# A change to a kernel

A Trainium2 kernel in raw Bass. Each change is traced through the code before it is run; then its result is given, and at the end why.

## The inputs

From the reference program:

~~~python
D_MODEL = 1024
BATCH = 1
SEQ = 256
DEPTH = 2
D_MLSTM = D_MODEL
N_MLSTM_HEADS = 4
MLSTM_HEAD_DIM = D_MLSTM // N_MLSTM_HEADS
D_CONV = D_MODEL
N_CONV_GROUPS = 8
D_MIX = D_MLSTM + D_CONV
D_IN_PROJ = 2 * D_MLSTM + 2 * D_CONV
MLSTM_CONV_K = 4
CONFORMER_CONV_K = 31
CHUNK = 128
D_FF = 4 * D_MODEL
N_ADA = 6
EPS = 1e-6
DEPTH_2 = 1
MEM_LEN = 256
RMS_EPS = 1e-6
NEG_INF = -1e30
FORCE = 1e6
POOL_WINDOWS = (2, 4, 8, 16)
POOL_GROUPS = len(POOL_WINDOWS)
POOL_GROUP_DIM = D_MODEL // 8
POOL_WIDTH = POOL_GROUPS * POOL_GROUP_DIM
NSA_HEADS = 16
NSA_KV_HEADS = 4
NSA_GROUP = NSA_HEADS // NSA_KV_HEADS
HEAD_DIM = 64
NSA_WIDTH = NSA_HEADS * HEAD_DIM
KV_WIDTH = NSA_KV_HEADS * HEAD_DIM
CMP_LEN = 32
CMP_STRIDE = 16
SEL_BLOCK = 64
N_SELECT = 16
WINDOW = 512
NSA_Q_BLOCK = 64
X_HEADS = 4
X_HEAD_DIM = 128
X_WIDTH = X_HEADS * X_HEAD_DIM
N_BUCKETS = 32
MAX_DISTANCE = 128
PEER_HEADS = 8
N_KEYS = 128
N_EXPERTS = N_KEYS * N_KEYS
PEER_QDIM = 256
PEER_HALF = PEER_QDIM // 2
def setup_inputs(seed=0):
    out = dict(first_inputs(seed))
    for name, value in second_inputs(seed + 1).items():
        if name != "x":
            out[name + "_2"] = value
    return out
def setup_inputs(seed=0):
    import zlib
    import numpy as np
    out = dict(_drawn_inputs(seed))
    spreads = {}
    factors = {'b_conv_m': 5.224,
     'g_mh': 3.716,
     'b_dw': 3.966,
     'g_cn': 2.967,
     'b_cn': 8.0,
     'pe_k_2': 64.0,
     'g_mem_2': 8.0,
     'g_ffn_2': 5.874,
     'rel_bias_2': 3.061,
     'pool_scale_2': 3.895}
    for name, (base, spread) in spreads.items():
        noise = np.random.default_rng([zlib.crc32(name.encode()), seed]).standard_normal(out[name].shape)
        drawn = base * np.exp(spread * noise) if base else spread * noise
        out[name] = __import__('jax').numpy.asarray(drawn.astype(out[name].dtype))
    for name, factor in factors.items():
        out[name] = (out[name] * factor).astype(out[name].dtype)
    return out
~~~

## The kernel

This version passes the check below. Parts that the changes do not touch are left out, as marked.

~~~python
from contextlib import ExitStack
import concourse.bass as bass
import numpy as np
from concourse import mybir
ALU = mybir.AluOpType
ACT = mybir.ActivationFunctionType
AX = mybir.AxisListType
F32 = mybir.dt.float32
U32 = mybir.dt.uint32
P = 128
T = 256
D = 1024
CT = D // P
DEPTH = 2
# ... lines 15 to 21 left out
SLOT = 2048
RING = 4
ADA_TILES = 48
ADA_FIRST = 16
# ... lines 26 to 28 left out
W_IN_ORDER = [8, 12, 9, 13, 10, 14, 0, 1, 2, 3, 11, 15, 4, 5, 6, 7]
B_ADA, G_PRE_MIX, G_PRE_MLP, G_POST_MIX, G_POST_MLP = 0, 48, 56, 64, 72
B_CONV_M, G_MH, B_DW, G_CN, B_CN = 80, 88, 96, 104, 112
W_DW, W_CONV = 120, 368
NPC = 400
NH, G, R, HD = 16, 4, 4, 64
N_BUCKETS = 32
CMP_LEN, CMP_STRIDE = 32, 16
NCMP = (T - CMP_LEN) // CMP_STRIDE + 1
# ... lines 38 to 54 left out
G_MIX2, G_MEM2, POOL_SC2 = 0, 8, 16
UNITS = [(g, s) for g in range(G) for s in range(2)] + [("x", 0), ("x", 1)]
FILL = [["pool0", "pool1"], ["gm0", "gm1"], ["gm2", "gm3"], ["gm4", "gm5"], ["gm6", "gm7"], ["gm8", "gm9"],
        ["mix", "gm10", "gm11"], ["pool_out0", "pool_out1"], ["nsa_out0", "nsa_out1"], ["nsa_out2", "nsa_out3"]]
def weight_jobs():
    jobs = []
    for l in range(DEPTH):
# ... lines 62 to 80 stand in the diff
        jobs += [(j, 2, 0) for j in names if j != "mix"]
    jobs += [(f"x_out{j}", 2, 0) for j in range(2)]
    jobs += [(f"peer_q{j}", 2, 0) for j in range(1, PH - 3)]
    return jobs
# ... lines 85 to 161 left out
def build_program(nc, a, out):
    ctx = ExitStack()
    with ctx:
        def sb(name, shape, dt=F32):
            return ctx.enter_context(nc.sbuf_tensor(name, shape, dt))
        ring = sb("ring", [P, RING, SLOT])
# ... lines 168 to 184 left out
        def piece(lo, n):
            return region[:, lo:lo + n]
# ... lines 187 to 191 left out
        merged = piece(10240, 2048).rearrange("p (c t) -> p c t", t=T)
        q2T = piece(12288, 2048).rearrange("p (c t) -> p c t", t=T)
        cmpT = piece(14336, 1024).rearrange("p (m c t) -> p m c t", m=2, t=T)
        oxT = piece(14336, 1024).rearrange("p (c t) -> p c t", t=T)
        k2T = [piece(lo, 1024).rearrange("p (g t) -> p g t", t=T) for lo in (15360, 14336)]
# ... lines 197 to 211 stand in the diff
        qpT = piece(0, 4096).rearrange("p (c t) -> p c t", t=T)
        subT = piece(30720, 2048).rearrange("p (c t) -> p c t", t=P)
        s_sb = piece(0, 4096).rearrange("p (b c t) -> p b c t", b=PH, t=P)
        h_tok = piece(8192, 2048).rearrange("p (s d) -> p s d", s=2)
# ... lines 216 to 219 left out
        uv = [piece(lo, 2 * D) for lo in (4096, 6144, 14336, 16384, 18432, 22528, 12288, 20480, 24576, 10240, 26624)]
        uv += [xT[:, :, :].rearrange("p c t -> p (c t)")]
        FREE = 6
        eq = piece(28672, 1024)
# ... lines 224 to 229 stand in the diff
        wvT = tmp[:, :, :]
        y = hT
# ... lines 232 to 246 left out
        ident = sb("ident", [P, P])
        ones = sb("ones", [P, P])
        eps_col = sb("eps_col", [P, 1])
# ... lines 250 to 271 left out
        pc2 = sb("pc2", [P, 20])
# ... lines 273 to 284 left out
        mstat = sb("mstat", [P, 2, 2])
# ... lines 286 to 291 left out
        half = small_piece(256, 64).bitcast(U32).rearrange("p (c k) -> p c k", c=2)
        half_f = small_piece(320, 64).rearrange("p (c k) -> p c k", c=2)
        part = small_piece(384, 64).rearrange("p (c k) -> p c k", c=2)
# ... lines 295 to 302 left out
        bias_dram = nc.dram_tensor("bias_dram", (P, NH, 512), F32, kind="Internal").ap()
        pj = [ctx.enter_context(nc.psum_tensor(f"pj{i}", [P, 2, T], F32)) for i in range(2)]
        st = ctx.enter_context(nc.psum_tensor("st", [P, CT, T], F32))
        ms = [ctx.enter_context(nc.psum_tensor(f"ms{i}", [P, 2, T], F32)) for i in range(2)]
        sems = {}
        def sem(name):
            if name not in sems:
                sems[name] = ctx.enter_context(nc.semaphore(name))
            return sems[name]
        ring_full = [sem(f"ring_full{i}") for i in range(RING)]
        jobs = weight_jobs()
        job_at = {j: n for n, j in enumerate(jobs)}
        full_at = []
# ... lines 316 to 322 stand in the diff
        GATE_BANK = banks
        banks += 1
        for (g, s), names in zip(UNITS, FILL):
            for k, name in enumerate(names):
# ... lines 327 to 340 left out
        def _(sp):
            sp.dma_start(c_act, a["c"].partition_broadcast(P)).then_inc(sem("c_in"), 16)
            n = 0
            for what in EARLY:
                if what == "x":
                    sp.dma_start(xT[:, :, :], a["x_cols"]).then_inc(sem("x_in"), 16)
                elif what == "cols":
                    sp.dma_start(pc[:, :, :], a["cols"]).then_inc(sem("params_in"), 16)
                elif what == "ring":
                    sp.dma_start(ring[:, n, :], a["ring_w"][n]).then_inc(ring_full[n], 16)
                    n += 1
# ... lines 352 to 357 stand in the diff
                if l:
                    sp.wait_ge(sem("head_done"), H * l)
                sp.dma_start(wqkv[:, :, :, :], a["wqkv"][l]).then_inc(sem("wqkv_in"), 16)
                sp.dma_start(wg[:, :, :], a["wg"][l]).then_inc(sem("wg_in"), 16)
                if l:
                    sp.wait_ge(sem("x_spread"), 2 * l)
                else:
                    sp.wait_ge(sem("x_summed"), 2)
                sp.dma_start(wvT, a["wvT"][l].rearrange("p (c d) -> p c d", d=DH)).then_inc(sem("wg_in"), 16)
                sp.dma_start(bg[0:2 * H, :], a["b_gates"][l].rearrange("(g o) -> g o", o=1)).then_inc(sem("wg_in"), 16)
            for n, (name, l, j) in enumerate(jobs):
                if n >= RING:
                    sp.wait_ge(sem("slot_used"), n - RING + 1)
                    sp.dma_start(ring[:, n % RING, :], a["ring_w"][n]).then_inc(ring_full[n % RING], 16)
                if name == "w_in" and j == 3:
# ... lines 373 to 379 stand in the diff
                elif name == "x_out1":
# ... lines 381 to 386 stand in the diff
                sp.dma_start(out[0, P * s:P * s + P, lo:hi], h_tok[:, s, lo:hi]).then_inc(sem("out_done"), 16)
            sp.wait_ge(sem("out_done"), 48)
        @block.gpsimd
        def _(pool):
            nc.gpsimd.memset(ident[:, :], 0.0).then_inc(sem("pool_c"), 1)
# ... lines 392 to 428 left out
            for n in range((DEPTH * ADA_TILES - ADA_FIRST) // 2):
# ... lines 430 to 437 stand in the diff
            pool.wait_ge(sem("mix_ready"), DEPTH * CT)
# ... lines 439 to 443 left out
            for s in range(2):
                n = P * (s + 1)
                src = bass.AP(tensor=bias_dram.tensor, offset=255 - P * s, ap=[[NH * 512 - 1, P], [512, NH], [1, n]])
                pool.dma_start(bias[s], src).then_inc(sem("toeplitz_in"), 16)
            pool.wait_ge(sem("memT_ready"), 1)
            pool.dma_start(rc, a["rcount"].partition_broadcast(P)).then_inc(sem("pool_in"), 16)
            pool.wait_ge(sem("x_ready"), 2 * DEPTH * CT)
# ... lines 451 to 453 left out
            pool.dma_start(g_ffn, a["g_ffn_2"].partition_broadcast(P)).then_inc(sem("g_ffn_in"), 16)
# ... lines 455 to 478 left out
        def _(pe):
            bank = 0
            emptied = {"proj_drained": 0, "merge_drained": 0}
            emptied_at = []
            def take_bank(by="proj_drained", other=False):
                nonlocal bank
                if bank >= 2 and not other:
                    pe.wait_ge(sem(emptied_at[bank - 2][0]), emptied_at[bank - 2][1])
                emptied[by] += 1
                emptied_at.append((by, emptied[by]))
                bank += 1
                return pj[(bank - 1) % 2]
            def ring_slot(job):
                n = job_at[job]
                pe.wait_ge(ring_full[n % RING], full_at[n])
                return ring[:, n % RING, :]
# ... lines 495 to 506 left out
                nc.tensor.matmul(ms[1][:, 0, :], ones[:, :], x_diag, start=True, stop=True).then_inc(sem("x_spread"), 1)
# ... lines 508 to 541 stand in the diff
                i = nc.tensor.matmul(ms[1][:, 0, :], ones[:, :], tmp[:, c, :], start=(c == 0), stop=(c == CT - 1))
            i.then_inc(sem("x_summed"), 1)
# ... lines 544 to 547 left out
            def wide_tile(job, m, b):
# ... lines 549 to 551 left out
                if m == 1:
                    i.then_inc(sem("slot_used"), 1)
            def wide(name, l, js, first_wait=None):
                if first_wait is not None:
                    banks = [take_bank(), take_bank()]
# ... lines 557 to 563 left out
                                i.then_inc(sem("slot_used"), 1)
# ... lines 565 to 569 left out
            def wide_first(js):
                banks = [take_bank(), take_bank()]
                def step(n, k):
# ... lines 573 to 575 left out
                    if k == CT - 1:
                        i.then_inc(sem("slot_used"), 1)
# ... lines 578 to 583 left out
                        step(1, late)
            for l in range(DEPTH):
# ... lines 586 to 591 stand in the diff
                    if c == 0:
                        pe.wait_ge(sem("wg_in"), 48 * (l + 1))
# ... lines 594 to 600 left out
                drained = bank
# ... lines 602 to 612 left out
                for hp in range(2):
                    for s in range(2):
                        if s == 0:
                            pe.wait_ge(sem("proj_drained"), drained - 2 * (1 - hp))
# ... lines 617 to 623 left out
                for n, j in enumerate(W_IN_ORDER[10:12]):
                    b = take_bank()
                    for m in range(2):
                        wide_tile(("w_in", l, j), m, b)
# ... lines 628 to 633 stand in the diff
                pe.wait_ge(sem("proj_drained"), bank)
                pe.wait_ge(sem("wvg_kept"), l + 1)
                for m, src in enumerate((U, qT, kT)):
# ... lines 637 to 645 left out
                i.then_inc(sem("fg_moved"), 1)
                if l:
# ... lines 648 to 655 stand in the diff
                pe.wait_ge(sem("m_ready"), l + 1)
                for s in range(2):
                    i = nc.tensor.transpose(ms[0][:, 0, H * s:H * s + H], lrow[:, 2, P * s:P * s + P], ident[0:H, 0:H])
                i.then_inc(sem("r_turned"), 1)
                nc.tensor.matmul(st[0:64, 5, :], rows_at, lrow[:, 1, :], start=True, stop=True).then_inc(sem("r_turned"), 1)
# ... lines 661 to 712 left out
                group_sums(1)
                head_var(3).then_inc(sem("var_made"), 1)
# ... lines 715 to 732 stand in the diff
                        if j == 0 and half:
                            pe.wait_ge(sem("mix_ready"), CT * l + k - 7)
# ... lines 735 to 737 left out
                    if half:
                        i.then_inc(sem("slot_used"), 1)
# ... lines 740 to 747 left out
                    q = c // 2
                    i = nc.tensor.matmul(ms[0][32 * q:32 * q + 32, 0, :], to_rows(c % 2), tmp[:, c, :], start=(c % 2 == 0), stop=(c % 2 == 1))
# ... lines 750 to 755 stand in the diff
                    at = 2 * (c % 4) + c // 4
                    q = 32 * (at // 2)
                    i = nc.tensor.matmul(st[:, at, :], row_of(q, at % 2, 32), vwide[q:q + 32, :], start=True, stop=True)
                    if at % 2:
                        i.then_inc(sem("gn_spread"), 1)
                for j in range(8):
                    if j < len(begun):
                        b = begun[j]
                    else:
# ... lines 765 to 781 stand in the diff
                                         start=True, stop=True).then_inc(sem("mem_turned"), 1)
                    if j % 2 == 0:
                        b = take_bank()
                    if j == 1:
                        pe.wait_ge(sem("proj_drained"), hidden)
                    for k in range(16):
# ... lines 788 to 794 stand in the diff
                w = second_slot(name).rearrange("p (k n) -> p k n", k=k_tiles)
                b = take_bank(by)
                for n, m in enumerate(tiles):
                    for k in range(k_tiles):
                        i = nc.tensor.matmul(b[:, n, :], w[:, k, P * m:P * m + P], src[:, k, :], start=(k == 0), stop=(k == k_tiles - 1))
                if last:
                    i.then_inc(sem("slot_used"), 1)
                else:
                    i.then_inc(sem("half_slot"), 1)
            def tokens(name, src):
# ... lines 805 to 809 left out
                i.then_inc(sem("slot_used"), 1)
# ... lines 811 to 817 left out
                        i.then_inc(sem("slot_used"), 1)
# ... lines 819 to 824 left out
                i.then_inc(sem("slot_used"), 1)
# ... lines 826 to 842 left out
                        i.then_inc(sem("slot_used"), 1)
# ... lines 844 to 854 left out
                    pe.wait_ge(sem("scores_kept"), u)
# ... lines 856 to 875 left out
            pe.wait_ge(sem("vx_kept"), 1)
# ... lines 877 to 884 left out
                pe.wait_ge(sem("scores_kept"), 8 + 2 * (1 - s))
# ... lines 886 to 1004 left out
                    pe.wait_ge(sem("late_in"), 64)
# ... lines 1006 to 1012 left out
                    i.then_inc(sem("slot_used"), 1)
# ... lines 1014 to 1044 left out
        def _(act):
            steps = 0
            def link(i):
                nonlocal steps
                steps += 1
                i.then_inc(sem("act_step"), 1)
                act.wait_ge(sem("act_step"), steps)
            norms = 0
            bank = 0
# ... lines 1054 to 1060 left out
            def norm_pair(n):
                act.wait_ge(sem("sums_kept"), n + 1)
                nc.scalar.activation(y_inv, y_sum, ACT.Sqrt, bias=eps_col[:, 0:1], scale=1.0 / D).then_inc(sem("y_std"), 1)
                act.wait_ge(sem("y_inv_ready"), n + 1)
                for s in range(2):
                    i = nc.scalar.activation(y_diag[:, P * s:P * s + P], ident[:, :], ACT.Copy, scale=y_inv[:, s:s + 1])
                i.then_inc(sem("y_diag_ready"), 1)
                std_x()
# ... lines 1069 to 1078 left out
            def drain(dst, func, n=2, job=None, other=None):
                nonlocal bank, qkv
                if job:
                    act.wait_ge(sem("slot_used"), job_at[job] + 1)
                else:
                    qkv += 1
                    act.wait_ge(sem("qkv_made"), qkv)
                i = nc.scalar.activation(dst, (other or pj[bank % 2])[:, 0:n, :], func)
                i.then_inc(sem("proj_drained"), 1)
                bank += 1
                return i
            h_tiles = 0
            def finish_h(l, shift):
                nonlocal h_tiles
                for c in range(CT):
                    h_tiles += 1
                    act.wait_ge(sem("h_scaled"), h_tiles)
                    nc.scalar.activation(hT[:, c, :], hT[:, c, :], ACT.Identity, bias=modc[:, l, shift + c:shift + c + 1]).then_inc(sem("h_ready"), 1)
            def drain_y(l, which, c, job, other=None):
                nonlocal bank
                n = 2 * l + which - 2
                act.wait_ge(sem("slot_used"), job_at[job] + 1)
                src = (other or pj[bank % 2])[:, 0, :]
                nc.scalar.activation(y[:, c, :], src, ACT.Copy, scale=mod_scale[:, l, which, c:c + 1]).then_inc(sem("y_kept"), 1)
                if c > 1:
                    act.wait_ge(sem("y_summed"), CT * n + c)
                nc.scalar.activation(y_sq if c else y_acc, src, ACT.Square).then_inc(sem("proj_drained"), 1)
                bank += 1
                act.wait_ge(sem("y_kept"), CT * n + c + 1)
                nc.scalar.activation(yg_sq if c else yg_acc, y[:, c, :], ACT.Square).then_inc(sem("y_squared"), 1)
# ... lines 1109 to 1124 stand in the diff
                        act.wait_ge(sem("qkv_made"), qkv)
                        for h in (2 * hp, 2 * hp + 1):
                            i = nc.scalar.activation(vtok[:, s, DH * h:DH * h + DH], pj[bank % 2][:, h % 2, :], ACT.Identity, accum_out=v_mean[:, H * s + h:H * s + h + 1])
                        i.then_inc(sem("proj_drained"), 1)
                        bank += 1
                drain_u(l, W_IN_ORDER[10:11])
                act.wait_ge(sem("proj_drained"), bank)
# ... lines 1132 to 1135 left out
                for h in range(H):
                    act.wait_ge(sem("conv_m_ready"), H * l + h + 1)
                    nc.scalar.activation(xc[:, 2 * h:2 * h + 2, :], xc[:, 2 * h:2 * h + 2, :], ACT.Silu).then_inc(sem("xc_ready"), 1)
                    if h == 1:
                        drain_u(l, W_IN_ORDER[11:12])
                        act.wait_ge(sem("wvg_made"), l + 1)
                        nc.scalar.copy(wvg, ms[0][:, 0, 0:64]).then_inc(sem("wvg_kept"), 1)
                    if h:
                        drain(qT[:, 2 * h - 2:2 * h, :], ACT.Copy)
                drain(qT[:, 6:8, :], ACT.Copy)
                for h in range(H):
                    drain(kT[:, 2 * h:2 * h + 2, :], ACT.Copy)
                act.wait_ge(sem("gates_made"), l + 1)
                nc.scalar.activation(gates[:, :], ms[0][:, 0, :], ACT.Identity, bias=bg[:, 0:1]).then_inc(sem("gates_kept"), 1)
                act.wait_ge(sem("qkv_made"), 12 * (l + 1))
                act.wait_ge(sem("fg_moved"), l + 1)
                link(nc.scalar.activation(fgr[:, 0, :], ms[0][0:H, 1, :], ACT.Copy))
                link(nc.scalar.activation(fgr[:, 1, :], fgr[:, 0, :], ACT.Abs))
                link(nc.scalar.activation(fgr[:, 1, :], fgr[:, 1, :], ACT.Exp, scale=-1.0))
# ... lines 1155 to 1161 stand in the diff
                nc.scalar.activation(en_rows, st[0:64, 5, :], ACT.Exp, scale=-1.0)
                for h in range(H):
# ... lines 1164 to 1168 left out
                    nc.scalar.activation(qT[:, 2 * h:2 * h + 2, :], st[:, 6:8, :], ACT.Square).then_inc(sem("hm_squared"), 1)
                    if h < 3:
                        drain_u(l, [5 + h])
# ... lines 1172 to 1179 stand in the diff
                act.wait_ge(sem("var_made"), 2 * l + 2)
                nc.scalar.activation(vwide[:, :], ms[0][:, 0, :], ACT.Sqrt, bias=eps_col[:, 0:1], scale=1.0 / P).then_inc(sem("var_std"), 1)
                for c in range(CT):
                    if c % 2 == 0:
                        act.wait_ge(sem("gn_scaled"), 4 * l + c // 2 + 1)
                    nc.scalar.activation(U[:, 16 + c, :], U[:, 16 + c, :], ACT.Silu, bias=pc[:, l, B_CN + c:B_CN + c + 1],
                                         scale=pc[:, l, G_CN + c:G_CN + c + 1]).then_inc(sem("mix_ready"), 1)
                for c in range(CT):
                    if c == 0:
                        act.wait_ge(sem("mod_kept"), 2 if l == 0 else 5)
# ... lines 1190 to 1197 stand in the diff
                    link(nc.scalar.activation(link_dst, pj[bank % 2][:, :, :], ACT.Relu))
                    nc.scalar.activation(link_dst, link_dst, ACT.Square).then_inc(sem("proj_drained"), 1)
                    bank += 1
# ... lines 1201 to 1217 stand in the diff
                norm_pair(2 * l + 1)
            def drain2(dst, name, func=ACT.Copy, shape=None):
                nonlocal bank
                act.wait_ge(sem("slot_used"), job_at[(name, 2, 0)] + 1)
                src = pj[bank_of()][:, :, :]
                if shape:
                    src = src.rearrange("p a t -> p (a t)")
                bank += 1
                return nc.scalar.activation(dst, src, func).then_inc(sem("proj_drained"), 1)
# ... lines 1227 to 1229 left out
            def keep_keys(m, name):
                nonlocal bank
                act.wait_ge(sem("slot_used"), job_at[(name, 2, 0)] + 1)
                for hf in range(2):
                    lo = HD * hf
# ... lines 1235 to 1240 stand in the diff
            act.wait_ge(sem("proj_drained"), bank)
# ... lines 1242 to 1258 left out
            nc.scalar.copy(cmpv[:, :, :].rearrange("p g c -> p (g c)"), ms[0][:, 0, 32:32 + 2 * NCMP]).then_inc(sem("cmp_kept"), 1)
            drain2(qxT[:, 0:2, :], "qx0")
            act.wait_ge(sem("bgate_made"), 1)
            nc.scalar.activation(bgate[:, :, :].rearrange("p s n -> p (s n)"), pj[bank_of()][:, 0, 0:96], ACT.Sigmoid).then_inc(sem("proj_drained"), 1)
# ... lines 1263 to 1278 left out
                        i.then_inc(sem("proj_drained"), 1)
                        bank += 1
                    act.wait_ge(sem("proj_drained"), bank)
# ... lines 1282 to 1290 left out
                        act.wait_ge(sem("proj_drained"), bank)
# ... lines 1292 to 1308 left out
            for u, (g, s) in enumerate(UNITS):
# ... lines 1310 to 1316 left out
                for m in range(1 if g == "x" else 2):
                    for j in range(2 if g == "x" else s + 1):
                        turned += 1
                        act.wait_ge(sem("turned"), turned)
                        dst = probsT[:, m, j].rearrange("p r t -> p (r t)")
# ... lines 1322 to 1324 left out
                        nc.scalar.copy(dst, pj[bank_of()][:, :, :].rearrange("p a t -> p (a t)")).then_inc(sem("proj_drained"), 1)
                        bank += 1
                act.wait_ge(sem("spare_kept"), u + 1)
                act.wait_ge(sem("proj_drained"), bank)
# ... lines 1329 to 1339 left out
                i.then_inc(sem("proj_drained"), 1)
                bank += 1
                act.wait_ge(sem("proj_drained"), bank)
# ... lines 1343 to 1348 left out
                act.wait_ge(sem("slot_used"), job_at[("peer_q1", 2, 0)] + j)
                nc.scalar.copy(qpT[:, 2 * j:2 * j + 2, :], pj[bank_of()][:, :, :]).then_inc(sem("qp_kept"), 1)
                act.wait_ge(sem("qp_kept"), j + 2)
                act.sem_inc(sem("proj_drained"), 1)
# ... lines 1353 to 1382 left out
                    act.sem_inc(sem("proj_drained"), 1)
# ... lines 1384 to 1391 left out
                act.sem_inc(sem("proj_drained"), 1)
# ... lines 1393 to 1424 left out
        def _(dve):
# ... lines 1426 to 1432 left out
            def link(i):
                dve.wait_ge(sem("dve_step"), count(i))
# ... lines 1435 to 1461 left out
            def sum_pair(n, between=None):
                for c in range(CT):
                    dve.wait_ge(sem("y_kept"), CT * n + c + 1)
                    if c:
                        dve.wait_ge(sem("y_summed"), CT * n + c)
                    i = nc.vector.tensor_tensor(xy if c else xy_acc, xT[:, c, :], y[:, c, :], ALU.mult)
                    if 0 < c < CT - 1:
                        made = count(i)
                        dve.wait_ge(sem("y_squared"), CT * n + c + 1)
                        nc.vector.tensor_tensor(y_acc, y_acc, y_sq, ALU.add)
                        nc.vector.tensor_tensor(yg_acc, yg_acc, yg_sq, ALU.add)
                        dve.wait_ge(sem("dve_step"), made)
                        i = nc.vector.tensor_tensor(xy_acc, xy_acc, xy, ALU.add)
                    i.then_inc(sem("y_summed"), 1)
                    if between:
                        between(c)
            def norm_pair(n, then):
                dve.wait_ge(sem("sums_made"), n + 1)
                link(nc.vector.tensor_copy(sums[:, 2:8], ms[0][:, 0, 0:6]))
                link_to(nc.vector.tensor_tensor(sums[:, 2:8], sums[:, 2:8], ms[0][:, 0, 6:12], ALU.add), "sums_kept", n + 1)
                dve.wait_ge(sem("y_std"), n + 1)
                link_to(nc.vector.reciprocal(y_inv, y_inv), "y_inv_ready", n + 1)
                link(nc.vector.tensor_tensor(t_sum, yg_sum, y_inv, ALU.mult))
                link(nc.vector.scalar_tensor_tensor(t_sum, xy_sum, 2.0, t_sum, ALU.mult, ALU.add))
                link(nc.vector.tensor_tensor(t_sum, t_sum, y_inv, ALU.mult))
                link(nc.vector.tensor_tensor(x_sum, x_sum, t_sum, ALU.add))
                keep_x_sum()
                invert_x()
                dve.wait_ge(sem("y_spread"), n + 1)
                def scale_y(c):
                    return count(nc.vector.tensor_tensor(y[:, c, :], y[:, c, :], ms[0][:, 0, :], ALU.mult))
                scaled = [scale_y(0)]
                for c in range(CT):
                    dve.wait_ge(sem("dve_step"), scaled[c])
                    nc.vector.tensor_tensor(xT[:, c, :], xT[:, c, :], y[:, c, :], ALU.add).then_inc(sem("x_ready"), 1)
                    if c + 1 < CT:
                        scaled.append(scale_y(c + 1))
                    dve.wait_ge(sem("x_ready"), CT * n + c + 1)
                    then(c)
# ... lines 1501 to 1519 left out
                dve.wait_ge(sem("proj_drained"), 60 * l + (2 * pair + 2 if pair < 3 else 16))
# ... lines 1521 to 1524 left out
                dve.wait_ge(sem("proj_drained"), 60 * l + 10)
# ... lines 1526 to 1529 left out
            def ada_tile(w, at=None):
                nonlocal ada_at
                at = ada_at if at is None else at
                nc.vector.tensor_tensor_reduce(w, w, c_act, 1.0, 0.0, ALU.mult, ALU.add, mod_sum[:, at:at + 1]).then_inc(sem("ada_used"), 1)
# ... lines 1534 to 1538 left out
            def first_h(c):
                dve.wait_ge(sem("ada_used"), 2 * c + 2)
# ... lines 1541 to 1543 left out
            def ada_chunks(count_):
                first = (ada_at - ADA_FIRST) // 2
                for n in range(first, first + count_):
# ... lines 1547 to 1558 stand in the diff
                for n in kinds:
                    src, g, one = ((8, G_PRE_MIX, 1.0), (32, G_PRE_MLP, 1.0), (16, G_POST_MIX, 0.0), (40, G_POST_MLP, 0.0))[n]
                    i = nc.vector.scalar_tensor_tensor(mod_scale[:, l, n, :], modc[:, l, src:src + 8], one, pc[:, l, g:g + 8], ALU.add, ALU.mult)
                link(i)
                dve.sem_inc(sem("mod_kept"), 1)
# ... lines 1564 to 1578 left out
            dve.wait_ge(sem("consts"), 1)
            dve.sem_inc(sem("mod_kept"), 1)
# ... lines 1581 to 1586 stand in the diff
                long_conv(l, 3, range(KC if l else KC - 5))
                dve.wait_ge(sem("softplus"), l + 1)
# ... lines 1589 to 1640 left out
                nc.vector.reciprocal(vwide[:, :], vwide[:, :]).then_inc(sem("var_inverse"), 1)
                for b in range(4):
                    dve.wait_ge(sem("gn_spread"), 4 * l + b + 1)
                    nc.vector.tensor_tensor(U[:, 16 + 2 * b:18 + 2 * b, :], U[:, 16 + 2 * b:18 + 2 * b, :], st[:, 2 * b:2 * b + 2, :], ALU.mult).then_inc(sem("gn_scaled"), 1)
# ... lines 1645 to 1653 left out
                    ada_chunks(ADA_TILES // 2)
                    modulation(1, 0, 48, (0, 1, 2, 3))
# ... lines 1656 to 1662 stand in the diff
            for m in range(2):
                for g in range(2):
                    for hf in range(2):
                        src = cmpT[:, m, g, 16 * hf:16 * hf + 16 * NCMP].rearrange("p (c i) -> p c i", i=16)
# ... lines 1667 to 1674 left out
            dve.wait_ge(sem("proj_drained"), GATE_BANK - 5)
            both_halves(k2T[0])
            dve.wait_ge(sem("proj_drained"), GATE_BANK - 3)
# ... lines 1678 to 1680 left out
            dve.wait_ge(sem("proj_drained"), GATE_BANK)
# ... lines 1682 to 1684 left out
            def merge(job, tiles, branch, how):
# ... lines 1686 to 1688 left out
                src = pj[b][:, :, :]
                g = gm[:, CT * branch + tiles:CT * branch + tiles + 2, :]
                dst = merged[:, tiles:tiles + 2, :]
# ... lines 1692 to 1702 left out
                    dve.wait_ge(sem("vx_kept"), 1)
                if g == "x":
                    link(nc.vector.tensor_scalar(pb[:, 0], st[:, 0:R, :], float(P) ** -0.5, None, ALU.mult))
                    dve.sem_inc(sem("scores_kept"), 1)
# ... lines 1707 to 1716 left out
                dve.sem_inc(sem("scores_kept"), 1)
# ... lines 1718 to 1739 left out
            def pool_windows():
# ... lines 1741 to 1743 left out
                src = poolT
                for k in range(4):
                    sh, dst = 1 << k, win[k % 2]
                    nc.vector.tensor_copy(dst[:, k:4, 0:sh], src[:, k:4, 0:sh])
                    link(nc.vector.tensor_tensor(dst[:, k:4, sh:T], src[:, k:4, sh:T], src[:, k:4, 0:T - sh], ALU.add))
                    src = dst
# ... lines 1750 to 1865 left out
                    dve.wait_ge(sem("late_in"), 64)
# ... lines 1867 to 1890 left out
~~~

## The check

Each version is built for the chip and then run in the instruction-level simulator with its race detector on. The run must end, and the outputs must be finite and agree with the reference within bounds. A version can fail by a data race, a semaphore race, a deadlock, NaN or inf, wrong values, a read of memory that it has not written, or a refusal by the build. The simulator fills memory that was never written with NaN and refuses most reads of bytes that still belong to an earlier tile. The race detector takes semaphore waits and drains, with what follows from them, as order. Queue order serves between TensorE's matmuls and transposes, except in the row-tile case below; on another engine it does not order a compute instruction's write after an earlier compute instruction's read, whatever the distance. It also counts as data races, when nothing orders them, two engines on one PSUM bank and 32-partition quadrant, reads included; two matmuls from different row tiles of one tiling mode into one bank and quadrant; and two Pool instructions in which different Q7 cores both read or both write the same 16 partitions, the cores being counted from each operand's start partition. A wait on an engine's compute instruction covers its earlier compute instructions. Most reads of SBUF or PSUM bytes last written under another tensor's name are refused, padding included.

## Change 1, to the kernel above

~~~diff
--- before.py
+++ after.py
@@ -62,19 +62,16 @@
         for j in W_IN_ORDER:
             jobs.append(("w_in", l, j))
             if l and j == 4:
-                jobs.append(("memk1", 2, 0))
-        if l:
-            jobs.append(("memv0", 2, 0))
+                jobs += [("memk1", 2, 1), ("memv0", 2, 0)]
+        jobs.append(("memv0", 2, 1) if l else ("memk0", 2, 0))
         for j in range(8):
             jobs.append(("w_out", l, j))
-        if l:
-            jobs.append(("memv1", 2, 0))
+        jobs.append(("memv1", 2, 0) if l else ("memk0", 2, 1))
         for j in range(16):
             jobs.append(("w_ff1", l, j))
         for j in range(16):
             jobs.append(("w_ff2", l, j))
-        if l == 0:
-            jobs.append(("memk0", 2, 0))
+        jobs.append(("memv1", 2, 1) if l else ("memk1", 2, 0))
     for j in ("kcmp", "vcmp", "q0", "q1", "q2", "q3", "ksel", "vsel", "kwin", "vwin", "qx0", "qx1"):
         jobs.append((j, 2, 0))
     for names in FILL:
@@ -197,15 +194,13 @@
         onehot = piece(16384, 512)
         bias_w = piece(16896, 512)
         rel = piece(17408, NH)
-        mem_square = piece(26624, 1024)
+        mem_square = piece(8192, 1024)
         v2 = piece(16384, 1024).rearrange("p (m s e) -> p m s e", m=2, s=2)
-        kxT = piece(22528, 1024).rearrange("p (c t) -> p c t", t=T)
         vx = piece(23552, 1024).rearrange("p (s e) -> p s e", s=2)
         probs = [piece(19456, 2048).rearrange("p (m r t) -> p m r t", m=2, r=R),
                  piece(24576, 2048).rearrange("p (m r t) -> p m r t", m=2, r=R)]
         probsT = piece(17408, 2048).rearrange("p (m j r t) -> p m j r t", m=2, j=2, r=R)
-        memtok = piece(22528, 2048).rearrange("p (s d) -> p s d", s=2)
-        memT = piece(24576, 2048).rearrange("p (c t) -> p c t", t=T)
+        memtok = piece(12288, 2048).rearrange("p (s d) -> p s d", s=2)
         bias = [piece(26624, 2048).rearrange("p (h t) -> p h t", h=NH), piece(28672, 4096).rearrange("p (h t) -> p h t", h=NH)]
         blk = tmp[:, :, :].rearrange("p c t -> p (c t)")[:, 0:1920].rearrange("p (m g c i) -> p m g c i", m=2, g=2, i=CMP_LEN)
         win = [tmp[:, 0:4, :], tmp[:, 4:8, :]]
@@ -224,6 +219,8 @@
         diag = piece(29696, 1024).rearrange("p (b q) -> p b q", b=NDIAG)
         cand = tmp[:, 0:2, :]
         aside = sb("aside", [P, SLOT + D])
+        memT = aside[:, 0:SLOT].rearrange("p (c t) -> p c t", t=T)
+        kxT = aside[:, SLOT:SLOT + D].rearrange("p (c t) -> p c t", t=T)
         g_fin = aside[:, SLOT:SLOT + D]
         y_acc, xy_acc, yg_acc, y_sq, yg_sq, xy = (tmp[:, k, :] for k in range(6))
         y_diag, x_diag = tmp[:, 6, :], tmp[:, 7, :]
@@ -316,7 +313,7 @@
         for n, j in enumerate(jobs):
             before = full_at[n - RING] if n >= RING else 0
             full_at.append(before + 16)
-        MERGE_BANKS, GATE_BANK, banks = [], None, 60 * DEPTH + 2
+        MERGE_BANKS, GATE_BANK, banks = [], None, 60 * DEPTH + 1
         for j in jobs[job_at[("kcmp", 2, 0)]:job_at[("vwin", 2, 0)] + 1]:
             banks += 1
         banks += 2
@@ -352,6 +349,8 @@
                 else:
                     j = int(what[3:])
                     sp.dma_start(ada_first[:, j], a["ada_first"][j]).then_inc(sem(f"ada_first{j}"), 16)
+            sp.wait_ge(sem("ada_used"), ADA_FIRST - 2)
+            sp.dma_start(memtok, a["mem_2"][0].rearrange("(s p) d -> p s d", p=P)).then_inc(sem("mem_in"), 16)
             sp.dma_start(pc2[:, :], a["cols2"]).then_inc(sem("params2_in"), 16)
             sp.dma_start(pe_T[:, :, :], a["pe_cols"]).then_inc(sem("params2_in"), 16)
             def load_layer(l):
@@ -373,7 +372,6 @@
                     load_layer(l)
                 elif name == "gm0":
                     sp.dma_start(query_late[0], a["query_late"][0]).then_inc(sem("late_in"), 16)
-                    sp.dma_start(g_fin, a["g_final_2"].partition_broadcast(P)).then_inc(sem("late_in"), 16)
                 elif name == "gm2":
                     sp.wait_ge(sem("x_ready"), 2 * DEPTH * CT)
                     sp.dma_start(query_late[1], a["query_late"][1]).then_inc(sem("late_in"), 16)
@@ -381,6 +379,8 @@
                     sp.wait_ge(sem("scores_kept"), 2 * G)
                     sp.wait_ge(sem("mix_kept"), 1)
                     sp.dma_start(query_late[2], a["query_late"][2]).then_inc(sem("late_in"), 16)
+            sp.wait_ge(sem("scores_kept"), len(UNITS))
+            sp.dma_start(g_fin, a["g_final_2"].partition_broadcast(P)).then_inc(sem("late_in"), 16)
             sp.wait_ge(sem("u_used"), SLOTS)
             for n, (s, lo, hi) in enumerate(((0, 0, D), (1, 0, 512), (1, 512, D))):
                 sp.wait_ge(sem("out_ready"), n + 1)
@@ -430,8 +430,6 @@
                 if n >= ADA_BUFS:
                     pool.wait_ge(sem("ada_used"), ADA_FIRST + 2 * (n - ADA_BUFS + 1))
                 pool.dma_start(ada_in[:, n % ADA_BUFS], a["ada_rest"][n]).then_inc(sem(f"ada_full{n % ADA_BUFS}"), 16)
-            pool.wait_ge(sem("mod_kept"), 5)
-            pool.dma_start(memtok, a["mem_2"][0].rearrange("(s p) d -> p s d", p=P)).then_inc(sem("mem_in"), 16)
             pool.wait_ge(sem("head_done"), H * DEPTH)
             pool.dma_start(onehot[0:N_BUCKETS, :], a["onehot"]).then_inc(sem("bias_in"), 16)
             pool.dma_start(rel[0:N_BUCKETS, :], a["rel_bias_2"]).then_inc(sem("bias_in"), 16)
@@ -508,34 +506,35 @@
             def keep_awake(b, n):
                 for _ in range(n):
                     nc.tensor.matmul(b, ones[:, :], causal[:, 0, :], start=True, stop=True)
-            def norm_pair(n, mem=None):
+            def norm_pair(n):
+                name, half = (("memk0", 1), ("memk1", 0), ("memv1", 0), ("memv1", 1))[n]
                 pe.wait_ge(sem("y_summed"), CT * n + CT - 1)
                 column_sums((y_acc, xy_acc, yg_acc), 0)
                 pe.wait_ge(sem("y_summed"), CT * n + CT)
                 pe.wait_ge(sem("y_squared"), CT * n + CT)
                 column_sums((y_sq, xy, yg_sq), 6).then_inc(sem("sums_made"), 1)
-                if mem:
-                    mem_half(mem, 0, st[:, 0:2, :])
-                else:
-                    keep_awake(st[:, 0, :], 3)
+                mem_part(name, half, 0, st[:, 0, :])
                 pe.wait_ge(sem("y_diag_ready"), n + 1)
                 nc.tensor.matmul(ms[0][:, 0, :], ones[:, :], y_diag, start=True, stop=True).then_inc(sem("y_spread"), 1)
                 spread_x()
-                if mem:
-                    mem_half(mem, 1, st[:, 0:2, :])
-                else:
-                    keep_awake(st[:, 0, :], 2)
-            def mem_half(name, n, b):
-                w = ring_slot((name, 2, 0)).rearrange("p (k n) -> p k n", k=CT)
-                if n == 0 and name == "memk0":
+                mem_part(name, half, 1, st[:, 0, :])
+            def mem_part(name, half, part, dst):
+                w = ring_slot((name, 2, half)).rearrange("p (k n) -> p k n", k=CT)
+                if part == 0 and (name, half) == ("memk0", 0):
                     pe.wait_ge(sem("memT_ready"), 1)
-                for k in range(CT):
+                for k in range(4 * part, 4 * part + 4):
                     if name[:4] == "memk":
-                        i = nc.tensor.matmul(b[:, n, :], w[:, k, P * n:P * n + P], memT[:, k, :], start=(k == 0), stop=(k == CT - 1))
+                        i = nc.tensor.matmul(dst, w[:, k, P * half:P * half + P], memT[:, k, :], start=(k == 0), stop=(k == CT - 1))
                     else:
-                        i = nc.tensor.matmul(b[:, n, :], memT[:, k, P * n:P * n + P], w[:, k, :], start=(k == 0), stop=(k == CT - 1))
-                if n:
+                        i = nc.tensor.matmul(dst, memT[:, k, P * half:P * half + P], w[:, k, :], start=(k == 0), stop=(k == CT - 1))
+                if part:
                     i.then_inc(sem("slot_used"), 1)
+            def turn_memory():
+                pe.wait_ge(sem("mem_scaled"), 2)
+                for c in range(CT):
+                    for s in range(2):
+                        i = nc.tensor.transpose(st[:, c, P * s:P * s + P], memtok[:, s, P * c:P * c + P], ident[:, :])
+                i.then_inc(sem("mem_turned"), 1)
             pe.wait_ge(sem("consts"), 1)
             for c in range(CT):
                 pe.wait_ge(sem("x_squared"), c + 1)
@@ -586,6 +585,7 @@
                 if l == 0:
                     wide_first(W_IN_ORDER[:2])
                     wide("w_in", l, W_IN_ORDER[2:10])
+                    turn_memory()
                 else:
                     wide("w_in", l, W_IN_ORDER[:10], 16 * l)
                 def fold_gates(c):
@@ -628,6 +628,7 @@
                         fold_gates(4 * n + 2 * m)
                         fold_gates(4 * n + 2 * m + 1)
                 if l:
+                    pe.wait_ge(sem("mem_kept"), 3)
                     wide_tile(("w_in", l, 4), 0, st[:, 0:2, :])
                 heads_of(0, xc, "xc_ready")
                 heads_of(1, xc)
@@ -648,8 +649,9 @@
                     take_bank(other=True)
                     wide_tile(("w_in", l, 4), 1, st[:, 0:2, :])
                     b = take_bank()
-                    for n in range(2):
-                        mem_half("memk1", n, b)
+                    for n, name in enumerate(("memv0", "memk1")):
+                        for part in range(2):
+                            mem_part(name, n, part, b[:, n, :])
                 else:
                     wide("w_in", l, [4])
                     keep_awake(st[:, 0, :], 6)
@@ -715,18 +717,14 @@
                 pe.wait_ge(sem("head_done"), H * (l + 1))
                 group_sums(2)
                 group_sums(3)
-                if l:
-                    b = take_bank()
-                    mem_half("memv0", 0, b)
+                name = "memv0" if l else "memk0"
+                mem_part(name, l, 0, ms[1][:, 0, :])
                 pe.wait_ge(sem("var_inverse"), 2 * l + 1)
                 for h in range(H):
                     q = 32 * (h % 2)
                     i = nc.tensor.matmul(st[:, 2 * (h % 2) + h // 2, :], row_of(q, h // 2, 32), vwide[q:q + 32, :], start=True, stop=True)
                 i.then_inc(sem("hm_spread"), 1)
-                if l:
-                    mem_half("memv0", 1, b)
-                else:
-                    keep_awake(ms[1][:, 0, :], 2)
+                mem_part(name, l, 1, ms[1][:, 0, :])
                 def out_half(j, b, half):
                     w = ring_slot(("w_out", l, j)).rearrange("p (k n) -> p k n", n=P)
                     for k in range(8 * half, 8 * half + 8):
@@ -750,6 +748,7 @@
                 i.then_inc(sem("var_made"), 1)
                 take_bank(other=True)
                 begun.append(ms[1])
+                pe.wait_ge(sem("mem_kept"), 4 if l else 1)
                 out_half(2, begun[2], 0)
                 pe.wait_ge(sem("var_inverse"), 2 * l + 2)
                 for c in range(CT):
@@ -765,17 +764,11 @@
                         b = take_bank()
                         out_half(j, b, 0)
                     out_half(j, b, 1)
-                norm_pair(2 * l, "memv1" if l else None)
+                norm_pair(2 * l)
                 wide("w_ff1", l, list(range(16)), 16 * l + 8)
                 hidden = bank
                 for j in range(16):
                     w = ring_slot(("w_ff2", l, j)).rearrange("p (k n) -> p k n", n=P)
-                    if l == 0 and j == 12:
-                        pe.wait_ge(sem("mem_scaled"), 1)
-                        for c in range(CT):
-                            for s in range(2):
-                                i = nc.tensor.transpose(st[:, c, P * s:P * s + P], memtok[:, s, P * c:P * c + P], ident[:, :])
-                        i.then_inc(sem("mem_turned"), 1)
                     if l == DEPTH - 1 and j == 4:
                         pe.wait_ge(sem("bias_in"), 32)
                         nc.tensor.matmul(ms[1][0:NH, :, :].rearrange("p a t -> p (a t)"), rel[0:N_BUCKETS, :], onehot[0:N_BUCKETS, :],
@@ -788,7 +781,7 @@
                         kk = 16 * (j % 2) + k
                         i = nc.tensor.matmul(b[:, 0, :], w[:, k, :], U[:, kk, :], start=(kk == 0), stop=(kk == 31))
                     i.then_inc(sem("slot_used"), 1)
-                norm_pair(2 * l + 1, "memk0" if l == 0 else None)
+                norm_pair(2 * l + 1)
             def second_slot(name):
                 return ring_slot((name, 2, 0))
             def columns(name, src, by="proj_drained", k_tiles=CT, tiles=(0, 1), last=True):
@@ -1109,16 +1102,35 @@
             def drain_u(l, js, other=None):
                 for j in js:
                     drain(U[:, 2 * j:2 * j + 2, :], ACT.Sigmoid if j >= 12 or 4 <= j < 8 else ACT.Copy, job=("w_in", l, j), other=other)
-            def keep_mem(dst, name):
-                act.wait_ge(sem("slot_used"), job_at[(name, 2, 0)] + 1)
-                return nc.scalar.copy(dst, st[:, 0:2, :])
+            def keep_mem(name, half, src):
+                act.wait_ge(sem("slot_used"), job_at[(name, 2, half)] + 1)
+                j = int(name[4:])
+                dst = kxT[:, 2 * j + half, :] if name[:4] == "memk" else vx[:, half, 256 * j:256 * j + 256]
+                return nc.scalar.copy(dst, src)
             for l in range(DEPTH):
                 finish_h(l, 0)
                 if l == 0:
                     nc.scalar.activation(gsum[:, 0:1], eps_col[:, :], ACT.Sigmoid)
                 if l:
-                    keep_mem(kxT[:, 0:2, :], "memk0")
-                drain_u(l, W_IN_ORDER[:10])
+                    keep_mem("memk1", 0, st[:, 0, :]).then_inc(sem("mem_kept"), 1)
+                    drain_u(l, W_IN_ORDER[:10])
+                else:
+                    drain_u(l, W_IN_ORDER[:4])
+                    act.wait_ge(sem("mem_in"), 16)
+                    for t in range(2):
+                        link(nc.scalar.activation(mem_square, memtok[:, t, :], ACT.Square, accum_out=mstat[:, 0, t:t + 1]))
+                    nc.scalar.activation(mstat[:, 1, :], mstat[:, 0, :], ACT.Sqrt, bias=eps_col[:, 0:1], scale=1.0 / D).then_inc(sem("mem_std"), 1)
+                    drain_u(l, W_IN_ORDER[4:8])
+                    act.wait_ge(sem("mem_scaled"), 1)
+                    for t in range(2):
+                        i = nc.scalar.activation(memtok[:, t, :], memtok[:, t, :], ACT.Copy, scale=mstat[:, 1, t:t + 1])
+                    i.then_inc(sem("mem_scaled"), 1)
+                    drain_u(l, W_IN_ORDER[8:10])
+                    act.wait_ge(sem("mem_turned"), 1)
+                    act.wait_ge(sem("params2_in"), 32)
+                    for m in range(CT):
+                        i = nc.scalar.activation(memT[:, m, :], st[:, m, :], ACT.Copy, scale=pc2[:, G_MEM2 + m:G_MEM2 + m + 1])
+                    i.then_inc(sem("memT_ready"), 1)
                 for hp in range(2):
                     for s in range(2):
                         qkv += 1
@@ -1155,7 +1167,9 @@
                 nc.scalar.activation(fgr[:, 2, :], fgr[:, 1, :], ACT.Ln, bias=ones[0:H, 0:1]).then_inc(sem("softplus"), 1)
                 drain_u(l, [4], st[:, 0:2, :] if l else None)
                 if l:
-                    drain(kxT[:, 2:4, :], ACT.Copy, job=("memk1", 2, 0))
+                    keep_mem("memk1", 1, pj[bank % 2][:, 1, :])
+                    keep_mem("memv0", 0, pj[bank % 2][:, 0, :]).then_inc(sem("proj_drained"), 1)
+                    bank += 1
                 act.wait_ge(sem("r_turned"), 2 * l + 1)
                 nc.scalar.copy(rcol[:, :, :].rearrange("p s h -> p (s h)"), ms[0][:, 0, 0:2 * H]).then_inc(sem("rcol_kept"), 1)
                 act.wait_ge(sem("r_turned"), 2 * l + 2)
@@ -1172,8 +1186,7 @@
                         nc.scalar.activation(gsum[:, 0:1], eps_col[:, :], ACT.Exp)
                 act.wait_ge(sem("var_made"), 2 * l + 1)
                 nc.scalar.activation(vrow, st[0:64, 2, :], ACT.Sqrt, bias=tiny_col[0:64, 0:1], scale=1.0 / DH).then_inc(sem("var_std"), 1)
-                if l:
-                    drain(vx[:, :, 0:256], ACT.Copy, job=("memv0", 2, 0))
+                keep_mem("memv0" if l else "memk0", l, ms[1][:, 0, :]).then_inc(sem("mem_kept"), 1)
                 for b in range(4):
                     act.wait_ge(sem("gn_centred"), 4 * l + b + 1)
                     nc.scalar.activation(tmp[:, 2 * b:2 * b + 2, :], U[:, 16 + 2 * b:18 + 2 * b, :], ACT.Square).then_inc(sem("gn_squared"), 1)
@@ -1190,8 +1203,7 @@
                     drain_y(l, 2, c, ("w_out", l, c), ms[1] if c == 2 else None)
                 norm_pair(2 * l)
                 finish_h(l, 24)
-                if l:
-                    keep_mem(vx[:, :, 256:512], "memv1").then_inc(sem("vx_kept"), 1)
+                keep_mem("memv1" if l else "memk0", 1 - l, st[:, 0, :]).then_inc(sem("mem_kept"), 1)
                 for j in range(16):
                     link_dst = U[:, 2 * j:2 * j + 2, :]
                     act.wait_ge(sem("slot_used"), job_at[("w_ff1", l, j)] + 1)
@@ -1201,17 +1213,6 @@
                 act.wait_ge(sem("mod_kept"), 4 if l == 0 else 5)
                 for c in range(CT):
                     drain_y(l, 3, c, ("w_ff2", l, 2 * c + 1))
-                    if l == 0 and c == 3:
-                        act.wait_ge(sem("mem_in"), 16)
-                        for t in range(2):
-                            link(nc.scalar.activation(mem_square, memtok[:, t, :], ACT.Square, accum_out=mstat[:, 0, t:t + 1]))
-                        nc.scalar.activation(mstat[:, 1, :], mstat[:, 0, :], ACT.Sqrt, bias=eps_col[:, 0:1], scale=1.0 / D).then_inc(sem("mem_std"), 1)
-                    if l == 0 and c == 5:
-                        act.wait_ge(sem("mem_turned"), 1)
-                        act.wait_ge(sem("params2_in"), 32)
-                        for m in range(CT):
-                            i = nc.scalar.activation(memT[:, m, :], st[:, m, :], ACT.Copy, scale=pc2[:, G_MEM2 + m:G_MEM2 + m + 1])
-                        i.then_inc(sem("memT_ready"), 1)
                     if l == DEPTH - 1 and c == 1:
                         act.wait_ge(sem("mem_turned"), 2)
                         nc.scalar.copy(bias_w[0:NH, 0:T], ms[1][0:NH, 0, :]).then_inc(sem("bias_rows"), 1)
@@ -1235,6 +1236,7 @@
                     i = nc.scalar.copy(k2T[m][lo:lo + HD, hf:G:2, :], pj[bank_of()][lo:lo + HD, :, :])
                 i.then_inc(sem("proj_drained"), 1)
                 bank += 1
+            keep_mem("memv1", 1, st[:, 0, :]).then_inc(sem("vx_kept"), 1)
             act.wait_ge(sem("params2_in"), 32)
             drain2(cmpT[:, 0], "kcmp")
             drain2(cmpT[:, 1], "vcmp")
@@ -1547,12 +1549,9 @@
                     dve.wait_ge(sem(f"ada_full{n % ADA_BUFS}"), 16 * (n // ADA_BUFS + 1))
                     for m in range(2):
                         ada_tile(ada_in[:, n % ADA_BUFS, m, :])
-            def scale_mem():
+            def invert_mem():
                 dve.wait_ge(sem("mem_std"), 1)
-                link(nc.vector.reciprocal(mstat[:, 1, :], mstat[:, 1, :]))
-                for t in range(2):
-                    i = nc.vector.tensor_scalar(memtok[:, t, :], memtok[:, t, :], mstat[:, 1, t:t + 1], None, ALU.mult)
-                i.then_inc(sem("mem_scaled"), 1)
+                nc.vector.reciprocal(mstat[:, 1, :], mstat[:, 1, :]).then_inc(sem("mem_scaled"), 1)
             def modulation(l, first, last_col, kinds):
                 dve.wait_ge(sem("ada_used"), ADA_TILES * l + last_col)
                 link(nc.vector.tensor_tensor(modc[:, l, first:last_col], mod_sum[:, ADA_TILES * l + first:ADA_TILES * l + last_col], pc[:, l, B_ADA + first:B_ADA + last_col], ALU.add))
@@ -1581,6 +1580,8 @@
             dve.wait_ge(sem("pool_c"), 13)
             for l in range(DEPTH):
                 long_conv(l, 0)
+                if l == 0:
+                    invert_mem()
                 long_conv(l, 1)
                 long_conv(l, 2)
                 short_conv(l)
@@ -1656,7 +1657,7 @@
                 if l == DEPTH - 1:
                     dve.wait_ge(sem("bias_in"), 32)
                     nc.vector.memset(bias_w[0:NH, T:512], NEG).then_inc(sem("bias_rows"), 1)
-                sum_pair(2 * l + 1, (lambda c: scale_mem() if c == 4 else None) if l == 0 else None)
+                sum_pair(2 * l + 1)
                 norm_pair(2 * l + 1, (lambda c: pre_norm(l + 1, 0, c)) if l + 1 < DEPTH else gain_norm_mix)
             dve.wait_ge(sem("cmpT_kept"), 1)
             dve.wait_ge(sem("params2_in"), 32)
~~~

### Trace

1. Hunks in order.
- `weight_jobs`: four full memory jobs become eight half jobs, keyed `(name, 2, half)`.
- Region views: `mem_square` moves to 8192 and `memtok` to 12288. `memT` and `kxT` move into `aside`.
- `banks` base changes from +2 to +1.
- SP: the `memtok` load moves here after `ada_used` 14, and the `g_fin` load moves to the end after `scores_kept` 10. Pool loses its `memtok` load.
- PE: `mem_part` replaces `mem_half`, `turn_memory` uses `st` in layer 0, and new `mem_kept` waits appear. Memory parts go to `st[:, 0, :]`, one `pj` bank and `ms[1][:, 0, :]`.
- ACT: `keep_mem` takes a half, and memory scaling moves from DVE to ACT in layer 0.
- DVE: `scale_mem` becomes `invert_mem`, after `long_conv(0, 0)`.

2. Could the early `memtok` load cycle? SP waits `ada_used` 14 after issuing everything in `EARLY`, including the first ring slots and all `ada_first` loads. The ada tiles read `c_act` and those loads. No printed line makes them need a later SP load, so no cycle shows. The base of `ada_first` is left out; 12288 = 6·2048 together with 14 = 2·7 fits its seventh pair.

3. Memory normalisation, layer 0. ACT drains four tiles, waits `mem_in` 16, and squares each half under `link`, so the two `mem_square` writes are ordered. It then increments `mem_std`. DVE needs `proj_drained` 2 for `long_conv(0, 0)`, then inverts and makes `mem_scaled` 1. ACT waits 1, rescales `memtok`, and makes it 2; PE waits 2. ACT's own increment follows its wait, so only DVE can meet 1. The in-place rescale follows linked squares, so its write-after-read is ordered. This closes.

4. `turn_memory` writes all of `st`. ACT reads it after `mem_turned` 1, before its `vtok` drains. The printed `st` write that follows in layer 0 is `keep_awake(st[:, 0, :], 6)`, after `pe.wait_ge(sem("proj_drained"), bank)`, which covers those ACT reads. The users of 8192 and 12288 are left out, so overlap with them is not judged.

5. `aside`. `kxT` is read by the x scores, and `g_fin` overwrites it after `scores_kept` 10, the number of units. Does SP reach that wait? With PH = 8 the last job needs consumption only through `x_out1`, so it need not wait for the peer phase that needs `late_in` 64. `memT` is last read in `norm_pair(3)`, whose `slot_used` precedes every gm0 issue. If `query_late[0]` lies there (line left out), the ring wait orders it.

6. Bank count. Layer 1 formerly took two extra `pj` banks (memk1, memv0). It now takes one, with one `proj_drained` from the second `keep_mem`, matching 60·2 + 1. This closes.

7. Ring order must equal PE consumption order, because SP frees slots by count: `sp.wait_ge(sem("slot_used"), n - RING + 1)`. Job indices:
- Layer 0: w_in 0–15, memk0 half 0 at 16, w_out 17–24, memk0 half 1 at 25, w_ff1 26–41, w_ff2 42–57, memk1 half 0 at 58.
- Layer 1: w_in starts at 59. `W_IN_ORDER` has 4 at position 12, so w_in 4 is job 71. `jobs += [("memk1", 2, 1), ("memv0", 2, 0)]` then makes memk1 half 1 job 72 and memv0 half 0 job 73. w_in 5, 6, 7 are 74, 75, 76.

Layer 0 consumption agrees: memk0 half 0 after `group_sums(3)`, half 1 in `norm_pair(0)`, memk1 half 0 in `norm_pair(1)`.

8. Layer 1 after w_in 4: `for n, name in enumerate(("memv0", "memk1")):` with `mem_part(name, n, part, b[:, n, :])`. Trip n = 0 is memv0 half 0, job 73, slot 73 % 4 = 1. Trip n = 1 is memk1 half 1, job 72, slot 0. Is the order reversed against the jobs? Yes: PE uses 73 before 72.

9. Count it. After `wide_tile(("w_in", l, 4), 1, ...)`, jobs 0–71 are consumed and `slot_used` is 72. The last matmul of memv0 part 1 makes it 73. SP's job 76 waits 76 − 4 + 1 = 73, so it starts `ring[:, 0, :]` ← `ring_w[76]`. Slot 0 still holds memk1 half 1, whose eight matmuls (k = 0..7) PE has yet to run. PE's wait is `ring_full[0]` ≥ 16·19 = 304, met by job 72's own load; it does not hold job 76 back. SP has no wait for the memk1 matmuls either. DMA write and PE reads of slot 0 are unordered.

10. Does the ACT side share the slip? `keep_mem("memk1", 1, pj[bank % 2][:, 1, :])` waits `slot_used` ≥ 72 + 1 = 73. That is memv0's increment, since memk1's is 74. ACT may read `b[:, 1, :]` while PE writes that same bank in memk1's matmuls. Both `b[:, 0, :]` and `b[:, 1, :]` lie in one 2 KiB bank across all quadrants; the Trainium skill's PSUM page says a TensorE write against a ScalarE read of one bank and quadrant collides. Earlier ACT waits (`fg_moved`, `softplus` work, w_in 4) do not cover memk1's matmuls: they precede them in PE order. The next `keep_mem` waits 74, one instruction too late.

11. Remaining places. `norm_pair(2)` uses memv1 half 0 after w_out, and `norm_pair(3)` memv1 half 1 after w_ff2; both match the job list. memv0 half 1 comes after all layer 1 w_in jobs and matches. `ms[1]` is released by `mem_kept` 1 or 4 before `out_half(2, ...)`. Layer 1 `mem_kept`: 1 and 2 in layer 0, 3 at the start of layer 1, 4 after `var_made`; the waits 3 and 4 fit. Whether `group_sums` holds data in `ms[1]` at the first part is on left-out lines.

12. Weighing: the swapped order in step 8 leaves two unordered pairs, both in layer 1: ACT's read of the `pj` bank against PE's memk1 writes, and job 76's DMA into slot 0 against PE's memk1 reads. Neither is ordered by any semaphore, so the detector should report one whatever the timing. Nothing printed before that point fails, and there is no cycle: each wait is met by a lower count. Wrong keys could follow, but the data race is expected first.

Verdict before the run: it fails with a data race (chance of passing: 4 in 100).

### Result

The version failed with a data race.

~~~text
RaceCondition: Single-core race (core 0)
WRITE(ring) without proper synchronization with prior op READ(ring) which is PE instruction #1479, but this WRITE is only synchronized with PE instructions through #1478. The current op is SDMA packets on HWDGE queue of SP (qSPDynamicHW) engines 0,1,2,3,4,5,6,7,8,9,10,11,12,13,14,15 (#98 on engine 0).
Prior Instruction I-3412 :  PE Matmult wait:S[ring_full0]>=304 out=[dt.float32@pj1_set+256:[[512, 128], [1, 256]]] in=[dt.float32@aside_set:[[3072, 128], [1, 256]], dt.float32@ring_set+128:[[8192, 128], [1, 128]]] start_tensor_calc=True stop_tensor_calc=False tile_size=(128, 128) tile_position=(0, 0) 
Current Instruction I-227 :  SP DMACopy wait:S[slot_used]>=73 out=[dt.float32@ring_set:[[8192, 128], [1, 2048]]] in=[dt.float32@in_ring_w_set+19922944:[[2048, 128], [1, 2048]]] queue=qSPDynamicHW mode=Copy oob_is_err=True cce_op=AluOpType.bypass single_packet=False ant_dge_precooked=True  update:S[ring_full0]+=16
~~~

## Trying a fix

Steps 8 to 10 found it: PE #1479, at `ring_full0` ≥ 304, reads job 72 (memk1 half 1), while SP's load for job 76 needs only `slot_used` 73, memv0's increment. Swapping the two jobs suits both sides: `keep_mem("memk1", 1, ...)` then waits 74. Swapping PE's order would leave that wait at 73 during memv0's writes to the shared bank.

~~~diff
--- before.py
+++ after.py
@@ -63,5 +63,5 @@
             jobs.append(("w_in", l, j))
             if l and j == 4:
-                jobs += [("memk1", 2, 1), ("memv0", 2, 0)]
+                jobs += [("memv0", 2, 0), ("memk1", 2, 1)]
         jobs.append(("memv0", 2, 1) if l else ("memk0", 2, 0))
         for j in range(8):
~~~

memv0 half 0 becomes job 72 in slot 0 and memk1 half 1 job 73 in slot 1, as PE uses them. Job 76 then waits for the end of memv0, and ACT's first read waits for both groups. Job and bank counts stay. The host packing of `ring_w` likely follows `weight_jobs`. The main risk is a fault hidden so far in the moved regions 8192, 12288, `aside` or the earlier `vx` write, whose other users are partly left out. Chance of passing: 77 in 100.

The patched version passed the check.

The run confirms the forecast: list and use now agree, and no hidden fault showed in the simulator; the patched version was not run on a chip. The patch cures the fault, adds no wait and gives up no part of the change. That the weights follow `weight_jobs` was a guess at left-out lines, which the passing values bear out.

## Why change 1 failed

The ring is freed by count alone, `sp.wait_ge(sem("slot_used"), n - RING + 1)`, so a count says which slot was read only while PE finishes the jobs in list order. That rule comes from the code. Before the change one job, memk1, stood after w_in 4, and memv0 came after all of w_in, where PE also used it. On a chip the DMA may overwrite weights still to be read, since engines are ordered only by semaphores (the Trainium skill, architecture page).

The trace in hindsight. The verdict before the run was right, and steps 7 to 9 decided it. Step 5 holds: memv1 half 1, the last reader of `memT`, is job 119 and makes `slot_used` 120, while SP's wait at gm0, job 134, is 131; `kxT` is ordered against `g_fin` through `scores_kept` 10. One step is too broad: step 4 says "The users of 8192 and 12288 are left out", but the views `h_tok` at 8192 and `q2T` at 12288 are printed, and so is one use of `h_tok`, SP's store to `out`.

Step 10's second pair, ACT's read against PE's writes in one bank, is real by the code but not named by the message; the patched version closes it too. Steps 2, 4, 5 and 11 left doubts on left-out lines; the patched version, which keeps those lines, passed, which answers them for the simulator only.

To carry over. When jobs share a ring freed by a running count, compare the job list with the consumer's order item by item wherever a change splits or reorders jobs; waits derived from a job's index shift with it.
